# A change to a kernel

A Trainium2 kernel in Tile. Each change is traced through the code before it is run; then its result is given, and at the end why.

## The inputs

From the reference program:

~~~python
D_MODEL = 2048
BATCH = 1
SEQ = 256
DEPTH = 1
DN_HEADS = 16
DN_DK = 128
DN_DV = 128
DN_CONV = 4
DN_CHUNK = 64
DN_QK = DN_HEADS * DN_DK
DN_VW = DN_HEADS * DN_DV
MB_HEADS = 16
MB_HD = 128
MB_W = MB_HEADS * MB_HD
MB_BLOCK = 256
MB_TOPK = 3
MB_Q_CHUNK = 32
RP_BUCKETS = 32
RP_MAX_DIST = 1024
D_FF = 5632
NORM_EPS = 1e-6
N_ADA = 9
IN_SIZES = (2 * DN_QK + DN_VW, DN_VW, DN_HEADS, DN_HEADS, MB_W, MB_W, MB_W, D_MODEL, D_MODEL)
IN_WIDTH = 2 * DN_QK + 2 * DN_VW + 2 * DN_HEADS + 3 * MB_W + 2 * D_MODEL
kernel_name = "hybrid_deltanet_moba_macaron_adaln"
_drawn_inputs = setup_inputs
def setup_inputs(seed: int = 0) -> dict:
    key = jax.random.key(seed)
    ks = jax.random.split(key, 26)
    f32 = jnp.float32
    L, D = DEPTH, D_MODEL
    conv_ch = 2 * DN_QK + DN_VW
    def nrm(k, shape, scale):
        return jax.random.normal(k, shape, f32) * scale
    def gain(k, shape):
        return 1.0 + 0.02 * jax.random.normal(k, shape, f32)
    dt = jnp.exp(jax.random.uniform(ks[12], (L, DN_HEADS), f32, math.log(1e-3), math.log(1e-1)))
    return {
        "x": nrm(ks[0], (BATCH, SEQ, D), 1.0),
        "c": nrm(ks[1], (BATCH, D), 1.0),
        "ada_w": nrm(ks[2], (L, D, N_ADA * D), 0.5 * D ** -0.5),
        "ada_b": nrm(ks[3], (L, N_ADA * D), 0.01),
        "norm1_g": gain(ks[4], (L, D)),
        "ffn1_w1": nrm(ks[5], (L, D, D_FF), D ** -0.5),
        "ffn1_w3": nrm(ks[6], (L, D, D_FF), D ** -0.5),
        "ffn1_w2": nrm(ks[7], (L, D_FF, D), D_FF ** -0.5),
        "norm2_g": gain(ks[8], (L, D)),
        "w_in": nrm(ks[9], (L, D, IN_WIDTH), D ** -0.5),
        "dn_conv_w": nrm(ks[10], (L, DN_CONV, conv_ch), 0.5),
        "dn_a_log": jnp.log(jax.random.uniform(ks[11], (L, DN_HEADS), f32, 1.0, 16.0)),
        "dn_dt_bias": dt + jnp.log(-jnp.expm1(-dt)),
        "dn_norm_g": gain(ks[13], (L, DN_DV)),
        "mb_q_norm_g": gain(ks[14], (L, MB_HD)),
        "mb_k_norm_g": gain(ks[15], (L, MB_HD)),
        "rel_bias": nrm(ks[16], (RP_BUCKETS, MB_HEADS), 0.5),
        "w_proj_a": nrm(ks[17], (L, DN_VW, D), DN_VW ** -0.5),
        "w_proj_b": nrm(ks[18], (L, MB_W, D), MB_W ** -0.5),
        "w_out": nrm(ks[19], (L, D, D), D ** -0.5),
        "norm3_g": gain(ks[20], (L, D)),
        "ffn2_w1": nrm(ks[21], (L, D, D_FF), D ** -0.5),
        "ffn2_w3": nrm(ks[22], (L, D, D_FF), D ** -0.5),
        "ffn2_w2": nrm(ks[23], (L, D_FF, D), D_FF ** -0.5),
    }
def setup_inputs(seed=0):
    import zlib
    import numpy as np
    out = dict(_drawn_inputs(seed))
    spreads = {}
    factors = {'ada_b': 7.202,
     'norm1_g': 8.0,
     'norm2_g': 8.0,
     'dn_a_log': 2.775,
     'dn_norm_g': 25.187,
     'mb_q_norm_g': 23.262,
     'mb_k_norm_g': 21.681,
     'rel_bias': 3.817,
     'norm3_g': 30.344}
    for name, (base, spread) in spreads.items():
        noise = np.random.default_rng([zlib.crc32(name.encode()), seed]).standard_normal(out[name].shape)
        drawn = base * np.exp(spread * noise) if base else spread * noise
        out[name] = __import__('jax').numpy.asarray(drawn.astype(out[name].dtype))
    for name, factor in factors.items():
        out[name] = (out[name] * factor).astype(out[name].dtype)
    return out
~~~

## The kernel

This version passes the check below. Parts that the changes do not touch are left out, as marked.

~~~python
import functools
import math
import sys
from collections import deque
from contextlib import ExitStack
import numpy as np
import concourse.bass as bass
import concourse.tile as tile
from concourse import mybir
from concourse._compat import with_exitstack
F32 = mybir.dt.float32
F32R = mybir.dt.float32r
AF = mybir.ActivationFunctionType
ALU = mybir.AluOpType
AX = mybir.AxisListType
P = 128
D = 2048
T = 256
NT = T // P
KT = D // P
FF = 5632
FA = 32
HEADS = 16
HG = 4
NG = HEADS // HG
EPS = 1e-6
BUCKETS = 32
MAX_DIST = 1024
NEG = -3.0e38
HS = P * (P + 1)
PAGES = 57
LEAD = 3
DEBUG = False
RING = 8
ADA_AHEAD = 3
ORDER = (("dn", 0), ("dn", 1), ("dn", 2), ("dn", 3), ("mv", 0), ("qk", 0), ("qk", 1), ("mv", 1), ("qk", 2), ("qk", 3))
ADA_AT = 200
ADA_EVERY = 1.3
GATES_EVERY = 1.27
GATES_AT = 100
OPEN = 9
FINISH = 3
SOON = 2
BLOCKS = ((0, 2), (2, 6), (6, 10), (10, 16))
ADA_BLOCKS = ((0, 2), (2, 6), (6, 10), (10, 16))
W_MM = 0.2268
W_STEP = 12 * W_MM
W_H = 1.0
W_L = 1.2
RESERVE = 1.0
DMA_LAG = 5.0
DMA_ISSUE = 0.4
AHEAD_LAST = 4.0
ENDS = 4
RAMP = 6
SPARE = 10
SPARE_ON = 3
HEADS_ON = 2
MB = 6
MB_MIX = 5
MARGIN = 0.3
HEADS_WAIT = 32.0
CON = {}
_n = 0
for _name, _w in (("ident", P), ("tri", P), ("one0", 1), ("one1", 1), ("eye16", 256),
                  ("lv4", P), ("lv5", P), ("incl", P)):
    CON[_name] = (_n, _n + _w)
    _n += _w
CON_W = _n
def shape_constants():
    i = np.arange(P)[:, None]
    j = np.arange(P)[None, :]
    same = (i // 64) == (j // 64)
    con = np.zeros((P, CON_W), np.float32)
    def put(name, m):
        con[:, CON[name][0]:CON[name][1]] = m
    put("ident", i == j)
    put("tri", (i <= j) & same)
    put("one0", i < 64)
    put("one1", i >= 64)
    for s in (4, 5):
        b = 1 << s
        put(f"lv{s}", ((i // (2 * b)) == (j // (2 * b))) & ((i // b) % 2 == 0) & ((j // b) % 2 == 1))
    put("eye16", np.eye(16).reshape(1, 256))
    put("incl", (i <= j) & same)
    m = np.arange(3 * P)
    dist = 2 * P - 1 - m
    d = np.maximum(dist, 0)
    half = BUCKETS // 2
    ratio = np.log(np.maximum(d, 1).astype(np.float32) / np.float32(half)).astype(np.float32)
    large = half + (ratio / np.float32(math.log(MAX_DIST / half)) * np.float32(BUCKETS - half)).astype(np.int32)
    bucket = np.where(d < half, d, np.minimum(large, BUCKETS - 1))
    hot = ((np.arange(BUCKETS)[:, None] == bucket[None, :]) & (dist >= 0)[None, :]).astype(np.float32)
    past = np.broadcast_to(np.where(dist >= 0, 0.0, NEG), (HEADS, 3 * P)).astype(np.float32)
    return {"k_con": con, "k_hot": hot, "k_past": np.ascontiguousarray(past)}
class Unit:
    def __init__(self, steps, evac, hooks=None):
        self.steps = steps
        self.evac = evac
        self.after = hooks
        self.banks = {}
class Step:
    __slots__ = ("unit", "kt", "cols", "x", "first", "last", "load", "wh", "wl", "xs", "ready")
def size(ap):
    n = 1
    for d in ap.shape[1:]:
        n *= d
    return n
class Clock:
    def __init__(self):
        self.PE = self.ACT = self.DVE = self.POOL = self.SP = 0.0
        self.after = self.turn = 0.0
        self.count = 0
        self.wrote, self.read = {}, {}
        self.spent = {"PE": 0.0, "ACT": 0.0, "DVE": 0.0, "POOL": 0.0, "SP": 0.0}
    def begin(self):
        self.turn = 0.0
        self.spent = dict.fromkeys(self.spent, 0.0)
    def seen(self, log, name, eng):
        t, by = log.get(name, (0.0, eng))
        return t + ((0.0 if eng == "PE" else 0.05) if by == eng else 0.2 if by == "PE" else 0.13)
    def free(self, name, eng):
        return max(self.seen(self.wrote, name, eng), self.seen(self.read, name, eng))
    def same_place(self, new, old):
        for log in (self.wrote, self.read):
            if old in log:
                log[new] = log[old]
    def add(self, eng, op, args, kw):
        self.count += 1
        aps = [(k, a) for k, a in (*enumerate(args), *kw.items()) if isinstance(a, bass.AP)]
        outs = [a.tensor.name for k, a in aps if k in (0, "out", "accum_out")]
        ins = [a.tensor.name for k, a in aps if k not in (0, "out", "accum_out")]
        out = args[0] if args else kw["out"]
        n = size(out)
        ps = any(x.startswith("bk") for x in ins)
        each = sum(size(a) == 1 for k, a in aps if k not in (0, "out", "accum_out")) if n > 1 else 0
        lag = 0.0
        if op == "dma_start":
# ... lines 139 to 146 left out
        elif eng == "ACT":
            cost = (0.055 if ps else 0.1) + 0.09 * (each + ("accum_out" in kw)) + n / 1200
        else:
            cost = 0.35 + 0.17 * n if op == "tensor_tensor" else 0.12 + n / 1000
# ... lines 151 to 159 left out
        self.after = end + lag + 0.2
        self.turn = max(self.turn, self.after)
class Timed:
    def __init__(self, engine, clock, name):
        self.engine, self.clock, self.name = engine, clock, name
    def __getattr__(self, op):
        f = getattr(self.engine, op)
        def call(*args, **kw):
            r = f(*args, **kw)
            self.clock.add(self.name, op, args, kw)
            return r
        return call
class Side:
    __slots__ = ("gen", "ready", "begun")
    def __init__(self, gen, ready):
        self.gen, self.ready, self.begun = gen, ready, False
@with_exitstack
def tile_hybrid_layer(ctx: ExitStack, tc: tile.TileContext, A, out, dbg=None):
    nc = tc.nc
    PS = bass.MemoryType.PSUM
    sb = ctx.enter_context(tc.tile_pool(name="sb", bufs=1))
    psp = ctx.enter_context(tc.tile_pool(name="psp", bufs=1, space=PS))
    drp = ctx.enter_context(tc.tile_pool(name="drp", bufs=1, space=bass.MemoryType.DRAM))
    ctx.enter_context(tc.manual_schedule())
    clk = Clock()
    V, S, PE, G, SY = (Timed(e, clk, n) for e, n in ((nc.vector, "DVE"), (nc.scalar, "ACT"), (nc.tensor, "PE"), (nc.gpsimd, "POOL"), (nc.sync, "SP")))
# ... lines 186 to 188 left out
    def live():
        held[:] = [t for t in held if sys.getrefcount(t) > 3]
        return len(held)
    def nm(s):
        serial[0] += 1
        return f"{s}_{serial[0]}"
    def page(shape=(P, 512), dt=F32):
        t = sb.tile(list(shape), dt, name=nm("pg"), tag="page", bufs=PAGES)
        taken[0] += 1
        held.append(t)
        return t
    def small(w, what="sm"):
        return sb.tile([P, w], F32, name=nm(what), tag=f"sm{w}", bufs=6)
    def const(w, name):
        return sb.tile([P, w], F32, name=name, tag=name, bufs=1)
    banks = {"m": deque(range(8)), "s": deque()}
    def set_banks(n):
        while len(banks["m"]) > n:
            banks["s"].append(banks["m"].pop())
        while len(banks["m"]) < n:
            banks["m"].appendleft(banks["s"].popleft())
    def bank(of="m"):
        b = banks[of][0]
        banks[of].rotate(-1)
        t = psp.tile([P, 512], F32, name=nm("bk"), tag=f"bk{b}", bufs=1)
        clk.same_place(t.tensor.name, banks.get(b))
        banks[b] = t.tensor.name
        return t
    def sbank():
        return bank("s")
    set_banks(MB)
    def lay_out():
        const(192, "convT")
        const(32, "mhalf")
        ring_tile((P, 1024))
        ring_done()
        held.remove(page())
        for t in ("uh", "ul"):
            sb.tile([P, KT, T], F32R, name=nm(t), tag=t, bufs=1)
        for t in ("wh", "wl"):
            sb.tile([P, 1024], F32R, name=nm(t), tag=t, bufs=LEAD + 1)
    def bc(ap, shape):
        return ap.to_broadcast(list(shape))
    ring = {"out": 0, "next": 0}
    def ring_tile(shape):
        ring["out"] += 1
        return sb.tile(list(shape), F32, name=nm("ring"), tag="ring", bufs=RING)
    def ring_done():
        ring["out"] -= 1
# ... lines 238 to 240 left out
    def C(name):
        return con[:, CON[name][0]:CON[name][1]]
    def C4(name):
        return C(name)[:, None, :].to_broadcast([P, HG, P])
    ident = C("ident")
    vecT = const(P, "vecT")
    ones = sb.tile([P, P], F32R, name="ones", tag="ones", bufs=1)
    G.memset(vecT, 1.0)
    S.copy(ones, vecT)
    mhalf = const(32, "mhalf")
    V.memset(mhalf, -0.5)
    unit_col = const(1, "unit")
    V.memset(unit_col, 1.0)
    def rows(name, n):
        a = A[name]
        return bass.AP(tensor=a.tensor, offset=a.offset, ap=[[P, n], [1, P]])
    csil = const(KT, "csil")
    adab = const(P, "adab")
    COL = {}
    def cols(name):
        return vecT[:, COL[name][0]:COL[name][1]]
    def silu_c():
        cr = page((KT, P))
        S.dma_start(cr, rows("c", KT))
        pb = sbank()
        PE.transpose(pb[:, :KT], cr, ident[:KT, :KT])
        S.activation(csil, pb[:, :KT], AF.Silu)
    def early_params(names):
        first = not COL
        ab = None
        if first:
            ab = page((P, P))
            nc.sync.dma_start(ab, rows("ada_b", P))
        vec = page((P, P))
        lo = at = max([0] + [hi for _, hi in COL.values()])
        for name, n in names:
            nc.sync.dma_start(vec[at - lo:at - lo + n, :], rows(name, n))
            COL[name] = (at, at + n)
            at += n
        yield
        for t, to, n in ((ab, adab, P),) * first + ((vec, vecT[:, lo:at], at - lo),):
            pb = sbank()
            PE.transpose(pb[:, :n], t[:n, :], ident[:n, :n])
            V.tensor_copy(to[:, :n], pb[:, :n])
    convT = const(192, "convT")
    gqk = const(1, "gqk")
    alog = const(HEADS, "alog")
    dtb = const(HEADS, "dtb")
    shT = {}
    gnT = {}
    for s in (1, 2, 3):
        shT[s] = const(KT, f"sh{s}")
        gnT[s] = const(KT, f"gn{s}")
    hsum = const(8, "hsum")
    scr = drp.tile([HEADS, P, 3 * P], F32, name="scr", tag="scr")
    lsc = [drp.tile([HG * HS], F32, name=f"lsc{t}", tag=f"lsc{t}") for t in range(NT)]
    gsc = drp.tile([NT * HEADS, P], F32, name="gsc", tag="gsc")
    xsc = [drp.tile([2 * HG * HS], F32, name=f"xsc{t}", tag=f"xsc{t}") for t in range(NT)]
    hsp = drp.tile([P, NT, D], F32, name="hsp", tag="hsp")
    def v3(ap, n=HG):
        return ap.rearrange("p (h c) -> p h c", h=n)
    def heads_view(t, n=0):
        return bass.AP(tensor=t.tensor, offset=t.offset + n * HG * HS, ap=[[P, P], [HS, HG], [1, P]])
    def diag_view(t, n=0):
        return bass.AP(tensor=t.tensor, offset=t.offset + n * HG * HS, ap=[[16 * P + 16, 8 * HG], [P, 16], [1, 16]])
    def late_params():
        cw = [page((P, P)) for _ in range(2)]
        a = A["dn_conv_w"]
        for n in range(2):
            S.dma_start(cw[n][:96, :], bass.AP(tensor=a.tensor, offset=a.offset + n * 96 * P, ap=[[P, 96], [1, P]]))
        for t, n in ((alog, "dn_a_log"), (dtb, "dn_dt_bias")):
            a = A[n]
            S.dma_start(t, bass.AP(tensor=a.tensor, offset=a.offset, ap=[[0, P], [1, HEADS]]))
        yield clk.PE + 8.0
        zero = page()
        V.memset(zero, 0.0)
        V.scalar_tensor_tensor(gqk, cols("mb_q_norm_g"), float(P) ** -0.5, cols("mb_k_norm_g"), op0=ALU.mult, op1=ALU.mult)
        yield
        for t in xsc:
            for n in range(2):
                S.dma_start(heads_view(t, n), v3(zero))
        for n in range(2):
            b = sbank()
            PE.transpose(b[:, :96], cw[n][:96, :], ident[:96, :96])
            V.tensor_copy(convT[:, n * 96:n * 96 + 96], b[:, :96])
        hot = page((BUCKETS, 3 * P))
        past = page((HEADS, 3 * P))
        rb = page((BUCKETS, HEADS))
        S.dma_start(hot, A["k_hot"])
        S.dma_start(past, A["k_past"])
        S.dma_start(rb, A["rel_bias"])
        yield clk.PE + 12.0
        b = sbank()
        PE.matmul(b[:HEADS, :3 * P], rb, hot, start=True, stop=True)
        bv = page((HEADS, 3 * P))
        V.tensor_add(bv, b[:HEADS, :3 * P], past)
        yield
        S.dma_start(scr, bv[:, None, :].to_broadcast([HEADS, P, 3 * P]))
    stream = []
    def load_w(kt, cl):
        def load():
            t = ring_tile((P, 1024))
            (w0, c0), (w1, c1) = cl
            if w0 is w1 and c1 == c0 + 512:
                nc.sync.dma_start(t, w0[kt * P:(kt + 1) * P, c0:c0 + 1024])
            else:
                for c, (w, o) in enumerate(cl):
                    nc.sync.dma_start(t[:, c * 512:(c + 1) * 512], w[kt * P:(kt + 1) * P, o:o + 512])
            return t
        return load
    def load_block(q, kt, r, secs):
        def load():
            lo, hi = ADA_BLOCKS[q]
            w = (hi - lo) * P
            t = ring_tile((P, r, len(secs), w))
            if r == 1:
                o = secs[0] * D + lo * P
                a = A["ada_w"]
                nc.sync.dma_start(t[:, 0, :, :], bass.AP(tensor=a.tensor, offset=a.offset + kt * P * 9 * D + o,
                                                         ap=[[9 * D, P], [D, len(secs)], [1, w]]))
                return t
            for n, sec in enumerate(secs):
                o = sec * D + lo * P
                nc.sync.dma_start(t[:, :, n, :], A["ada_w"][kt * P:(kt + r) * P, o:o + w].rearrange("(k p) n -> p k n", p=P))
            return t
        return load
    class Load:
        def __init__(self, fn):
            self.fn, self.tile, self.at = fn, None, len(stream)
            stream.append(self)
        def get(self):
            while ring["next"] <= self.at:
                one_load()
            return self.tile
    def one_load():
        x = stream[ring["next"]]
        x.tile = x.fn()
        ring["next"] += 1
    def fill():
        keep = ADA_AHEAD if ada["gen"] is not None else 0
        while ring["next"] < len(stream) and ring["out"] < RING - keep:
            one_load()
    def split(st):
        raw = st.load.get()
        if len(own) > LEAD and own[-LEAD - 1] not in done:
            st.wh, st.wl = ([page((P, 512), F32R) for _ in range(2)] for _ in range(2))
            for c in range(2):
                S.copy(st.wh[c], raw[:, c * 512:(c + 1) * 512])
                V.tensor_sub(st.wl[c], raw[:, c * 512:(c + 1) * 512], st.wh[c].bitcast(F32))
        else:
            wh = sb.tile([P, 1024], F32R, name=nm("wh"), tag="wh", bufs=LEAD + 1)
            wl = sb.tile([P, 1024], F32R, name=nm("wl"), tag="wl", bufs=LEAD + 1)
            for t in (wh, wl):
                clk.read[t.tensor.name] = (done.get(own[-LEAD - 1], 0.0) if len(own) > LEAD else 0.0, "PE")
            own.append(made[0])
            S.copy(wh, raw)
            V.tensor_sub(wl, raw, wh.bitcast(F32))
            st.wh, st.wl = ([w[:, c * 512:(c + 1) * 512] for c in range(2)] for w in (wh, wl))
        st.ready = clk.after
        ring_done()
    def split_x(src):
        t = page((P, 512), F32R)
        S.copy(t[:, 0:T], src)
        V.tensor_sub(t[:, T:2 * T], src, t[:, 0:T].bitcast(F32))
        return t
    def seed(u, tt):
        for c in range(2):
            u.banks[tt, c] = b = bank()
            if u.seed:
                S.copy(b, u.seed(tt, c))
    def mm(st, tt, c, i):
        xs, w = st.xs[c], (st.wh, st.wl, st.wh)[i]
        clk.PE += W_MM
        nc.tensor.matmul(st.unit.banks[tt, c], xs[i == 2][:, tt * P:(tt + 1) * P], w[c],
                  start=st.first and i == 0 and not st.unit.seed, stop=st.last and i == 2, skip_group_check=bool(st.unit.seed))
    def mms(st, tt):
        if st.first:
            if (tt, 0) not in st.unit.banks:
                seed(st.unit, tt)
            for c in range(2):
                clk.PE = max(clk.PE, clk.free(st.unit.banks[tt, c].tensor.name, "PE"))
        if not st.xs:
            st.xs = st.x()
        clk.PE = max(clk.PE, st.ready)
        one = st.xs[0] is st.xs[1] and not st.last
# ... lines 426 to 431 left out
        for c in range(2):
            clk.wrote[st.unit.banks[tt, c].tensor.name] = (clk.PE, "PE")
    side = deque()
    def aside(gen):
        side.append(Side(gen, clk.turn))
    price = {}
    def pump(v, s, force=False):
        for n, x in enumerate(list(side)):
            while x.ready + MARGIN <= clk.PE:
# ... lines 441 to 445 left out
                clk.begin()
                x.begun, count, pages = True, clk.count, taken[0]
                try:
                    t = next(x.gen)
# ... lines 450 to 458 left out
    def drain(until=None):
        force = False
        while side and not (until and until()):
            clk.PE = max(clk.PE, min(x.ready for x in side) + MARGIN)
            n = clk.count
            pump(1e9, 1e9)
            if clk.count == n:
                clk.PE += 0.5
                pump(1e9, 1e9, force=force)
                force = clk.count == n
    ada = {"gen": None, "every": 1, "n": 0}
    def ada_turn():
        if ada["gen"] is not None:
            ada["n"] += 1
            if ada["n"] >= ada["every"]:
                ada["n"] -= ada["every"]
                try:
                    next(ada["gen"])
                except StopIteration:
                    ada["gen"] = None
    def ada_start(gen, every):
        ada_rest()
        ada.update(gen=gen, every=every, n=0)
    def ada_rest():
        while ada["gen"] is not None:
            ada["every"] = ada["n"] = 1
            ada_turn()
    def ada_load(sec, kt, half):
        t = ring_tile((P, 1024))
        o = sec * D + half * 1024
        nc.sync.dma_start(t, A["ada_w"][kt * P:(kt + 1) * P, o:o + 1024])
        return t
    def ada_add(acc, x, kt, fresh):
        if fresh:
            V.tensor_scalar(acc, x, csil[:, kt:kt + 1], None, op0=ALU.mult)
        else:
            V.scalar_tensor_tensor(acc, x, csil[:, kt:kt + 1], acc, op0=ALU.mult, op1=ALU.add)
    def ada_section(sec, bias=False, ahead=None):
        ahead = ADA_AHEAD
        acc = [page() for _ in range(4)]
        if bias:
            for n in range(4):
                o = sec * D + n * 512
# ... lines 502 to 504 left out
        for i in range(2 * KT + ahead):
            if i < 2 * KT:
                q.append(ada_load(sec, i // 2, i % 2))
            if i >= ahead:
                kt, half = (i - ahead) // 2, (i - ahead) % 2
                t = q.popleft()
                for n in range(2):
                    ada_add(acc[half * 2 + n], t[:, n * 512:(n + 1) * 512], kt, kt == 0 and not bias)
                ring_done()
            yield
        return acc
    def ada_sum(acc, lo, n, to, b):
        for j in range(n):
            PE.transpose(b[:, j * P:(j + 1) * P], acc[:, j * P:(j + 1) * P], ident)
        V.tensor_reduce(to[:, lo:lo + n], b[:, :n * P].rearrange("p (j q) -> p j q", j=n), axis=AX.X, op=ALU.add)
    def ada_close(s, sec, scale, lo=0, hi=KT):
        t = (gnT if scale else shT)[s][:, lo:hi]
        V.tensor_add(t, t, adab[:, sec * KT + lo:sec * KT + hi])
        if scale:
            V.scalar_tensor_tensor(t, t, 1.0, cols(f"norm{s}_g")[:, lo:hi], op0=ALU.add, op1=ALU.mult)
    def ada_vec(s, sec, scale):
        acc = yield from ada_section(sec)
        for n in range(4):
            ada_sum(acc[n], n * 4, 4, (gnT if scale else shT)[s], sbank())
            yield
        ada_close(s, sec, scale)
    grow = {}
    def ada_gate(s, sec, mul):
        acc = yield from ada_section(sec, bias=True)
        r = [page() for _ in range(4)]
        for n in range(4):
            hi, lo = page((P, 512), F32R), page((P, 512), F32R)
            S.copy(hi, acc[n])
            V.tensor_sub(lo, acc[n], hi.bitcast(F32))
            yield
            b = sbank()
            PE.matmul(b, ones, hi, start=True, stop=False)
            PE.matmul(b, ones, lo, start=False, stop=True)
            S.activation(r[n], b, AF.Copy, scale=mul)
            yield
        grow[s] = r
    def chain(*gens):
        for g in gens:
            yield from g
    def norm_sum(h, tt, n):
        junk = page()
        S.activation(junk, h[tt][n], AF.Square, accum_out=hsum[:, tt * 4 + n:tt * 4 + n + 1])
    def norm_ms(tt, n):
        ms = small(1, "ms")
        V.tensor_reduce(ms, hsum[:, tt * 4:tt * 4 + n], axis=AX.X, op=ALU.add)
        V.tensor_scalar(ms, ms, 1.0 / D, EPS, op0=ALU.mult, op1=ALU.add)
        return ms
    def norm_rs(tt, most=None):
        ms = norm_ms(tt, 4) if most is None else small(1, "ms")
        if most is not None:
            V.scalar_tensor_tensor(ms, hsum[:, tt * 4 + 3:tt * 4 + 4], 1.0 / D, most, op0=ALU.mult, op1=ALU.add)
        state["rs", tt] = rs = small(1, "rs")
        G.tensor_tensor(rs, ms, mhalf[:, :1], op=ALU.pow)
    def norm_begin():
        uh = sb.tile([P, KT, T], F32R, name=nm("uh"), tag="uh", bufs=1)
        ul = sb.tile([P, KT, T], F32R, name=nm("ul"), tag="ul", bufs=1)
        state["u"] = (uh, ul)
    xns = {}
    def norm_x(h, k2, tts=range(NT)):
        n, o = k2 // 2, (k2 % 2) * T
        if k2 not in xns:
            xns[k2] = page()
        for tt in tts:
            S.activation(xns[k2][:, tt * T:(tt + 1) * T], h[tt][n][:, o:o + T], AF.Copy, scale=state["rs", tt])
    def norm_turn(k2, get, tts=range(NT)):
        b, xn = get(), xns[k2]
        for kk in range(2):
            for tt in tts:
                PE.transpose(b[:, kk * T + tt * P:kk * T + (tt + 1) * P], xn[:, tt * T + kk * P:tt * T + (kk + 1) * P], ident)
        return b
    def norm_part(s, k2, get, tts=range(NT), on_v=False, turn=True):
        uh, ul = state["u"]
        b = norm_turn(k2, get, tts) if turn else get()
        kt, lo, hi = k2 * 2, tts[0] * P, (tts[-1] + 1) * P
        t = page((P, 2, T))
        def one(to, kk, v):
            sh, gn = (x[s][:, kt + kk:kt + kk + 1] for x in (shT, gnT))
            if v:
                V.tensor_scalar(to[:, kk, lo:hi], b[:, kk * T + lo:kk * T + hi], gn, sh, op0=ALU.mult, op1=ALU.add)
            else:
                S.activation(to[:, kk, lo:hi], b[:, kk * T + lo:kk * T + hi], AF.Identity, bias=sh, scale=gn)
# ... lines 591 to 595 left out
        def rest():
            if on_v:
                for kk in range(2):
                    one(t, kk, True)
            V.tensor_sub(ul[:, kt:kt + 2, lo:hi], t[:, :, lo:hi], uh[:, kt:kt + 2, lo:hi].bitcast(F32))
# ... lines 601 to 608 left out
        def sums(tt, n):
            norm_sum(state["h"], tt, n)
        def end_0(tt):
            h = box["h"] = state["h"]
            norm_rs(tt, box.pop(tt))
            for k2 in range(2):
                norm_x(h, k2, (tt,))
        def most(tt):
            sums(tt, 2)
            box[tt] = norm_ms(tt, 3)
        def first_0():
            norm_begin()
            norm_part(s, 0, sbank, (0,), True)()
        def first_1():
            box["part"] = norm_part(s, 1, sbank, (0,), True)
        def second():
            most(1)
            sums(1, 3)
            box.pop("part")()
            end_0(1)
        def more(j):
            if j + 1 < KT // 2:
                norm_x(box["h"], j + 1)
            norm_part(s, j, sbank)
# ... lines 633 to 643 left out
    def unit(cl, kts, x, evac, before=None, tail=None, seed=None):
        u = Unit([], evac)
        u.seed = seed
        u.before, u.tail, u.at = before, tail, nsteps[0]
# ... lines 648 to 660 left out
    def program():
        return [st for u in units for st in u.steps]
# ... lines 663 to 666 left out
    def ramp():
        more = {}
        for at, u in ((u.at + len(u.steps) - u.ends, u) for u in units if u.ends > 2):
            for n in range(RAMP):
                more[at - RAMP + n + 1] = n + 1
        return more
    def split_to(n):
        steps = program()
        while made[0] < min(n, len(steps)):
            split(steps[made[0]])
            made[0] += 1
# ... lines 678 to 724 left out
                                clk.wrote[u.banks[tt, c].tensor.name] = (clk.PE, "PE")
# ... lines 726 to 749 left out
    def gated(which, c, after):
        def piece(u, tt, cc):
            if which not in grow:
                ada_rest()
            n = c * 2 + cc
            h = state["h"][tt][n]
            t = page()
            V.tensor_mul(t, u.banks[tt, cc], grow[which][n])
            V.tensor_add(h, h, t)
            if after:
                after(tt, n)
        return piece
    def both(piece):
        return lambda u, tt: [piece(u, tt, cc) for cc in range(2)]
    def square(tt, n):
        def late():
            norm_sum(state["h"], tt, n)
            yield
        if n < 2:
            aside(late())
    def ffn(which, w1, w3, w2, begin, after, opening=None):
        gT = {}
        def x_u(kt):
            def f():
                x = (state["u"][0][:, kt, :], state["u"][1][:, kt, :])
                return (x, x)
            return f
        def x_g(kt, c):
            def f():
                drain(lambda: kt // 2 in gT)
                o = kt % 2
                g = gT.pop(kt // 2) if c and o else gT[kt // 2]
                x = (g[0][:, o, :], g[1][:, o, :])
                return (x, x)
            return f
# ... lines 785 to 798 left out
        def up_evac(n):
            g = []
            def evac(u, tt):
                sg = page()
                S.activation(sg, u.banks[tt, 0], AF.Silu)
                gt = page()
                V.tensor_mul(gt, u.banks[tt, 1], sg)
                g.append(gt)
                if tt:
                    aside(to_T(n, g))
            return evac
        part = {}
        def part_evac(n, q):
            if q == len(BLOCKS) - 1:
                return up_evac(n)
            def evac(u, tt):
                for c in range(2):
                    if q == 0:
                        part[n, tt, c] = page()
                    S.copy(part[n, tt, c], u.banks[tt, c])
            return evac
        def part_seed(n, q):
            if q == 0:
                return None
            if q == len(BLOCKS) - 1:
                return lambda tt, c: part.pop((n, tt, c))
            return lambda tt, c: part[n, tt, c]
# ... lines 826 to 831 left out
                def add():
                    while which not in grow:
                        yield
                    for tt, cc in list(ys):
                        t = ys.pop((tt, cc))
                        n = c * 2 + cc
                        V.tensor_mul(t, t, grow[which][n])
                        V.tensor_add(state["h"][tt][n], state["h"][tt][n], t)
                        yield
# ... lines 841 to 857 left out
    W_IN = A["w_in"]
# ... lines 859 to 865 left out
    def x_u(kt):
        def f():
            x = (state["u"][0][:, kt, :], state["u"][1][:, kt, :])
            return (x, x)
        return f
    def heads_params():
# ... lines 872 to 900 left out
        W = NT * HEADS
# ... lines 902 to 904 left out
        V.tensor_scalar(be, be, 0.5, 0.5, op0=ALU.mult, op1=ALU.add)
# ... lines 906 to 910 left out
        S.activation(e, e, AF.Exp, scale=-1.0)
# ... lines 912 to 915 left out
        V.tensor_scalar(z, e, 2.0, None, op0=ALU.add)
# ... lines 917 to 924 left out
        V.scalar_tensor_tensor(acc, acc, 1.0, z, op0=ALU.add, op1=ALU.mult)
        V.tensor_scalar(x, x, 0.0, None, op0=ALU.max)
        V.scalar_tensor_tensor(acc, acc, 2.0, x, op0=ALU.mult, op1=ALU.add)
# ... lines 928 to 949 left out
        V.tensor_scalar(beh, be, 0.5, None, op0=ALU.mult)
# ... lines 951 to 958 left out
    def h4(name, tt, g):
        o = tt * HEADS + g * HG
        return dn[name][:, o:o + HG][:, :, None].to_broadcast([P, HG, P])
    def h1(name, tt, h):
        o = tt * HEADS + h
        return dn[name][:, o:o + 1]
    def dn_front(g, raws):
        xT = {}
        ss = sb.tile([P, 16], F32, name=nm("ssq"), tag="ssq", bufs=3)
        def conv(X, p):
# ... lines 969 to 975 left out
            S.copy(raw, b)
            def tap(j, hh):
                w = j * 48 + sec * HEADS + g * HG + 2 * p + hh
                return convT[:, w:w + 1]
# ... lines 980 to 990 left out
        def gate1(X, p):
            th = page()
            S.activation(th, xT[X, p], AF.Tanh, scale=0.5)
            return th
        def gate2(X, p, th):
            V.scalar_tensor_tensor(xT[X, p], th, 1.0, xT[X, p], op0=ALU.add, op1=ALU.mult)
        def sums(X, tt):
            b = sbank()
            for h in range(HG):
                PE.transpose(b[:, h * P:(h + 1) * P], xT[X, h // 2][:, (h % 2) * T + tt * P:(h % 2) * T + (tt + 1) * P], ident)
            if X == "k":
                t = page()
                S.copy(t, b)
                xT["t", tt] = t
            junk = page()
            for h in range(HG):
                o = (8 if X == "q" else 0) + tt * HG + h
                S.activation(junk[:, h * P:(h + 1) * P], b[:, h * P:(h + 1) * P], AF.Square, accum_out=ss[:, o:o + 1])
# ... lines 1009 to 1023 left out
        V.tensor_scalar(ss, ss, 0.25, EPS, op0=ALU.mult, op1=ALU.add)
        r = sb.tile([P, 16], F32, name=nm("rkq"), tag="rkq", bufs=3)
# ... lines 1026 to 1029 left out
        rk = sb.tile([P, 16], F32, name=nm("rk"), tag="rk", bufs=3)
# ... lines 1031 to 1033 left out
        sc = sb.tile([P, 32], F32, name=nm("dsc"), tag="dsc", bufs=3)
        sc4 = sc.rearrange("p (n t h) -> p n t h", n=4, t=NT)
        rk3 = rk[:, 0:8].rearrange("p (t h) -> p t h", t=NT)
        def of(name):
            return dn[name].rearrange("p (t n) -> p t n", t=NT)[:, :, g * HG:(g + 1) * HG]
# ... lines 1039 to 1049 left out
    def dn_blocks(g):
        R = [dn.setdefault(("r", g, tt), {}) for tt in range(NT)]
# ... lines 1052 to 1059 left out
        X = xz[0:64, 0:256].rearrange("p (i j) -> p i j", i=16)
        Z = xz[0:64, 256:512].rearrange("p (i j) -> p i j", i=16)
        G.tensor_copy(xz[0:64, 0:256], C("eye16")[0:64, :])
        yield
        for j in range(15):
# ... lines 1065 to 1068 left out
            if j % 3 == 2:
                yield
        S.copy(Z, X.rearrange("p i j -> p j i"))
        yield
        for tt in range(NT):
# ... lines 1074 to 1082 left out
    def dn_tile(g, tt):
        xT, sc = dn["x", g], dn["sc", g]
        R = dn.setdefault(("r", g, tt), {})
        def back(X):
            b = sbank()
            for h in range(HG):
                PE.transpose(b[:, h * P:(h + 1) * P], xT[X, h // 2][:, (h % 2) * T + tt * P:(h % 2) * T + (tt + 1) * P], ident)
            return b
        def mm4(lhs, rhs):
            b = sbank()
            for h in range(HG):
                PE.matmul(b[:, h * P:(h + 1) * P], lhs(h), rhs(h), start=True, stop=True)
            return b
        def blk(t):
            return lambda h: t[:, h * P:(h + 1) * P]
        def feat(X):
            return lambda h: xT[X, h // 2][:, (h % 2) * T + tt * P:(h % 2) * T + (tt + 1) * P]
        def s4(n):
            return sc[:, n, tt, :][:, :, None].to_broadcast([P, HG, P])
        gr = page()
        o = (tt * HEADS + g * HG) * P
        S.dma_start(gr, bass.AP(tensor=gsc.tensor, offset=gsc.offset + o, ap=[[0, P], [1, HG * P]]))
        kt = xT.pop(("t", tt))
        kbe = page()
        V.tensor_tensor(v3(kbe), v3(kt), s4(2), op=ALU.mult)
# ... lines 1108 to 1111 left out
        eR = page()
        S.activation(eR, gr, AF.Exp)
        dec = page()
        for h in range(HG):
            S.activation(dec[:, h * P:(h + 1) * P], gr[:, h * P:(h + 1) * P], AF.Abs, bias=h1("ngc", tt, g * HG + h))
        S.activation(dec, dec, AF.Exp, scale=-1.0)
        gr = None
        yield
# ... lines 1120 to 1128 left out
        L = page()
# ... lines 1130 to 1139 left out
        V.tensor_tensor(at, b, dec, op=ALU.mult)
        yield
        b = back("v")
        vb = page()
        V.tensor_tensor(v3(vb), v3(b), s4(3), op=ALU.mult)
# ... lines 1145 to 1149 left out
        X, Z = R.pop("X"), R.pop("Z")
        for s in (4, 5):
            b = mm4(blk(L), blk(Z))
            Y = page()
# ... lines 1154 to 1158 left out
            if s < 5:
# ... lines 1160 to 1162 left out
                X = page()
                S.copy(X, b)
                yield
        b = mm4(blk(kbe), blk(Z))
        for p in range(2):
            S.copy(wq[p][:, :, 64:192], b[:, p * T:(p + 1) * T].rearrange("p (h c) -> p h c", h=2))
        yield
        b = mm4(blk(Z), blk(vb))
        R["u"] = u = page()
        S.copy(u, b)
        R["ready"] = clk.after
    def dn_scan(g):
        rk = dn["rk", g]
        state_t = None
        for tt in range(NT):
            while "ready" not in dn.get(("r", g, tt), ()):
                yield
            R = dn["r", g, tt]
            yield R["ready"]
            o, vn = page(), R["u"]
            for ch in range(2):
                r0, r1 = ch * 64, ch * 64 + 64
                w0 = 64 - r0
                if state_t is not None:
                    b = sbank()
                    for h in range(HG):
                        PE.matmul(b[:, h * P:(h + 1) * P], R["wq"][h // 2][:, h % 2, ch * P:(ch + 1) * P],
                                  state_t[:, h * P:(h + 1) * P], start=True, stop=True)
                    V.tensor_sub(vn[r0:r1, :], vn[r0:r1, :], b[w0:w0 + 64, :])
                    S.copy(o[r0:r1, :], b[r0:r1, :])
                    yield
                if not (tt == 1 and ch == 1):
                    b = sbank()
                    for h in range(HG):
                        PE.matmul(b[:, h * P:(h + 1) * P], R["kd"][r0:r1, h * P:(h + 1) * P], vn[r0:r1, h * P:(h + 1) * P],
                                  start=True, stop=True)
                    if state_t is None:
                        state_t = page()
                        V.tensor_copy(state_t, b)
                    else:
                        for h in range(HG):
                            e = dn["tot"][:, ch * NT * HEADS + tt * HEADS + g * HG + h:][:, 0:1]
                            V.scalar_tensor_tensor(state_t[:, h * P:(h + 1) * P], state_t[:, h * P:(h + 1) * P], e,
                                                   b[:, h * P:(h + 1) * P], op0=ALU.mult, op1=ALU.add)
                    yield
            b = sbank()
            for h in range(HG):
                PE.matmul(b[:, h * P:(h + 1) * P], R["at"][:, h * P:(h + 1) * P], vn[:, h * P:(h + 1) * P], start=True, stop=True)
            lo = 0 if tt else 64
            V.tensor_add(o[lo:, :], b[lo:, :], o[lo:, :])
            if tt == 0:
                S.copy(o[0:64, :], b[0:64, :])
            dn["r", g, tt] = None
            dn.pop(("x", g), None)
            aside(dn_back(g, tt, o, rk))
            R = vn = None
    def dn_back(g, tt, o, rk):
        ss = small(4, "so")
        for h in range(HG):
            junk = page((P, P))
            S.activation(junk, o[:, h * P:(h + 1) * P], AF.Square, accum_out=ss[:, h:h + 1])
        yield
        s = rk[:, 8 + tt * HG:8 + (tt + 1) * HG]
# ... lines 1226 to 1232 left out
        V.scalar_tensor_tensor(a, a, 0.5, s, op0=ALU.mult, op1=ALU.mult)
# ... lines 1234 to 1250 left out
    def evac_qk(g):
        def evac(u, tt):
            r = raws_of.setdefault(g, {"q": [], "k": [], "v": [], "z": []})
            for c, X in enumerate("qk"):
                t = page()
                S.copy(t, u.banks[tt, c])
                r[X].append(t)
        return evac
    def evac_vz(g):
        def evac(u, tt):
            r = raws_of[g]
            t = page()
            S.copy(t, u.banks[tt, 0])
            r["v"].append(t)
            t = page()
            S.activation(t, u.banks[tt, 1], AF.Tanh, scale=0.5)
            V.scalar_tensor_tensor(t, t, 1.0, u.banks[tt, 1], op0=ALU.add, op1=ALU.mult)
            r["z"].append(t)
            if tt:
                aside(dn_front(g, raws_of.pop(g)))
        return evac
    mv = {}
    def evac_mv(c):
        def evac(u, tt):
            for cc in range(2):
                t = page()
                S.copy(t, u.banks[tt, cc])
                mv[c * 2 + cc, tt] = t
        return evac
    def evac_mqk(g):
        r = {"q": [], "k": []}
        def evac(u, tt):
            for c, X in enumerate("qk"):
                t = page()
                S.copy(t, u.banks[tt, c])
                r[X].append(t)
            if tt:
                aside(mb_group(g, r))
        return evac
    def mb_group(g, raws):
        ss = sb.tile([P, 16], F32, name=nm("mss"), tag="mss", bufs=2)
        for n, X in enumerate("qk"):
            for tt in range(NT):
                junk = page()
                for h in range(HG):
                    o = n * 8 + tt * HG + h
                    S.activation(junk[:, h * P:(h + 1) * P], raws[X][tt][:, h * P:(h + 1) * P], AF.Square, accum_out=ss[:, o:o + 1])
                yield
        V.tensor_scalar(ss, ss, 1.0 / P, EPS, op0=ALU.mult, op1=ALU.add)
        r = sb.tile([P, 16], F32, name=nm("mr"), tag="mr", bufs=2)
        G.tensor_tensor(r, ss, mhalf[:, :16], op=ALU.pow)
        yield
        xT = {}
        for n, X in enumerate("qk"):
            for tt in range(NT):
                t = raws[X][tt]
                sc = r[:, n * 8 + tt * HG:n * 8 + (tt + 1) * HG][:, :, None].to_broadcast([P, HG, P])
                V.tensor_tensor(v3(t), v3(t), sc, op=ALU.mult)
            yield
            for p in range(2):
                b = sbank()
                for hh in range(2):
                    for tt in range(NT):
                        o = (2 * p + hh) * P
                        PE.transpose(b[:, hh * T + tt * P:hh * T + (tt + 1) * P], raws[X][tt][:, o:o + P], ident)
                x = page()
                if X == "q":
                    S.activation(x, b, AF.Copy, scale=gqk[:, 0:1])
                else:
                    S.copy(x, b)
                xT[X, p] = x
                yield
        raws.clear()
        done = []
        for h in range(HG):
            while h - len(done) >= HEADS_ON:
                yield
            aside(mb_head(g, h, xT, done))
            yield clk.PE + 6.0
        while len(done) < HG:
            yield
        for tt in range(NT):
            del mv[g, tt]
        flags["mb"] += 1
    def mb_head(g, h, xT, done):
        bz = page((P, 3 * P))
        src = scr[g * HG + h]
        for o, w, to in ((P - 1, 2 * P, 0), (2 * P - 1, P, 2 * P)):
            S.dma_start(bz[:, to:to + w], bass.AP(tensor=src.tensor, offset=src.offset + o, ap=[[3 * P - 1, P], [1, w]]))
        yield
        q = xT["q", h // 2][:, (h % 2) * T:(h % 2 + 1) * T]
        k = xT["k", h // 2][:, (h % 2) * T:(h % 2 + 1) * T]
        b = sbank()
        PE.matmul(b[:, 0:T], q[:, P:T], k, start=True, stop=True)
        PE.matmul(b[:, T:T + P], q[:, 0:P], k[:, 0:P], start=True, stop=True)
        lg = page((P, 3 * P))
        V.tensor_add(lg, b[:, :3 * P], bz)
        mx = small(2, "mx")
        V.tensor_reduce(mx[:, 0:1], lg[:, 0:T], axis=AX.X, op=ALU.max)
        V.tensor_reduce(mx[:, 1:2], lg[:, T:], axis=AX.X, op=ALU.max)
        V.tensor_scalar(mx, mx, -1.0, None, op0=ALU.mult)
        yield
        sm = small(2, "smx")
        S.activation(lg[:, 0:T], lg[:, 0:T], AF.Exp, bias=mx[:, 0:1], accum_out=sm[:, 0:1])
        S.activation(lg[:, T:], lg[:, T:], AF.Exp, bias=mx[:, 1:2], accum_out=sm[:, 1:2])
        yield
        V.reciprocal(sm, sm)
        V.tensor_scalar(lg[:, 0:T], lg[:, 0:T], sm[:, 0:1], None, op0=ALU.mult)
        V.tensor_scalar(lg[:, T:], lg[:, T:], sm[:, 1:2], None, op0=ALU.mult)
        yield
        b = sbank()
        for to, frm in ((0, 2 * P), (P, 0), (2 * P, P)):
            PE.transpose(b[:, to:to + P], lg[:, frm:frm + P], ident)
        pT = page((P, 3 * P))
        S.copy(pT, b[:, :3 * P])
        yield
        b = sbank()
        PE.matmul(b[:, 0:T], mv[g, 0][:, h * P:(h + 1) * P], pT[:, 0:T], start=True, stop=False, skip_group_check=True)
        PE.matmul(b[:, P:T], mv[g, 1][:, h * P:(h + 1) * P], pT[:, T:], start=False, stop=True, skip_group_check=True)
        if h % 2 == 0:
            y_b[g * 2 + h // 2] = page((P, 2, T))
        V.tensor_copy(y_b[g * 2 + h // 2][:, h % 2, :], b[:, 0:T])
        done.append(h)
        yield
    merged = {}
    mergT = {}
    def x_proj(y, last):
        def x(kt):
            box = {}
            def f():
                t = box["t"]
                xu = (state["u"][0][:, kt, :], state["u"][1][:, kt, :])
                return (xu, (t[:, 0:T], t[:, T:]))
            def prep():
                box["t"] = split_x((y.pop(kt // 2) if last and kt % 2 else y[kt // 2])[:, kt % 2, :])
            f.prep = prep
            return f
        return x
    def x_m(kt, last):
        box = {}
        def f():
            t = box["t"]
            x = (t[:, 0:T], t[:, T:])
            return (x, x)
        def prep():
            drain(lambda: kt // 2 in mergT)
            box["t"] = split_x((mergT.pop(kt // 2) if last and kt % 2 else mergT[kt // 2])[:, kt % 2, :])
        f.prep = prep
        return f
# ... lines 1400 to 1426 left out
    def mixer():
# ... lines 1428 to 1432 left out
            def spill(n):
                SY.dma_start(hsp[:, n // 4, n % 4 * 512:(n % 4 + 1) * 512], h[n // 4][n % 4])
                h[n // 4][n % 4] = None
            for n in range(8):
                hooks.setdefault(mix_at[0] + 4 + n, []).append(lambda n=n: spill(n))
            def params(gen):
                clk.turn = clk.PE
                aside(gen())
# ... lines 1441 to 1444 left out
        def u_dn(g):
            u = unit([(W_IN, g * 512), (W_IN, oK + g * 512)], ks, x_u, evac_qk(g), before=[begin] if g == 0 else None)
            if g == 0:
                norm(2, units[-2], u)
            unit([(W_IN, oV + g * 512), (W_IN, oZ + g * 512)], ks, x_u, evac_vz(g))
        def u_mv(c):
            unit([(W_IN, oMV + c * 1024), (W_IN, oMV + c * 1024 + 512)], ks, x_u, evac_mv(c))
        def u_mqk(g):
            unit([(W_IN, oMQ + g * 512), (W_IN, oMK + g * 512)], ks, x_u, evac_mqk(g))
        for f, n in ORDER:
            {"dn": u_dn, "mv": u_mv, "qk": u_mqk}[f](n)
        hooks.setdefault(mix_at[0] + ADA_AT, []).append(
            lambda: ada_start(chain(ada_vec(3, 6, False), ada_vec(3, 7, True), ada_gate(2, 5, 1.0)), ADA_EVERY))
        def need_dn():
            drain(lambda: flags["dn"] == NG)
        def need_mb():
            drain(lambda: flags["mb"] == NG)
        def reload_h():
            state["h"] = [[page() for _ in range(4)] for _ in range(NT)]
            for tt in range(NT):
                for n in range(4):
                    nc.sync.dma_start(state["h"][tt][n], hsp[:, tt, n * 512:(n + 1) * 512])
# ... lines 1467 to 1475 left out
        at, lo = nsteps[0], len(stream)
# ... lines 1477 to 1504 left out
        order = [(max(at, at + n - LEAD), 0, n, x) for n, x in enumerate(mine)] + [(w, 1, n, x) for n, (w, x) in enumerate(when)]
# ... lines 1506 to 1522 left out
    def ada_load_blocks(q):
        lo, hi = ADA_BLOCKS[q]
        w = (hi - lo) * P
        r = max(1, 512 // w)
        xs = []
        for kt in range(0, KT, r):
            for secs in (((0, 1),) if 2 * w <= 1024 else ((0,), (1,))):
                x = Load(load_block(q, kt, r, secs))
                x.key = (q, kt, r, secs)
                xs.append(x)
        return xs
# ... lines 1534 to 1571 left out
    def start():
# ... lines 1573 to 1585 left out
        for i, x in enumerate(blocks[0]):
# ... lines 1587 to 1596 left out
            for k in range(r):
                col = csil[:, kt + k:kt + k + 1]
                for j in range(m):
                    PE.matmul(b[:, j:j + 1], t[:, k, 0, j * P:(j + 1) * P], col, start=kt + k == 0 and j == 0,
                              stop=kt + k == KT - 1, skip_group_check=True)
                ada_add(acc, t[:, k, 1, :], kt + k, kt + k == 0)
            ring_done()
# ... lines 1604 to 1619 left out
    def gates():
        ada_start(chain(ada_gate(1, 2, 0.5), ada_vec(2, 3, False), ada_vec(2, 4, True)), GATES_EVERY)
    def start2():
        grow.pop(2)
        set_banks(MB)
        ada_start(ada_gate(3, 8, 0.5), 3.5)
    def finish(tt, n):
        nc.sync.dma_start(out[tt * P:(tt + 1) * P, n * 512:(n + 1) * 512], state["h"][tt][n])
# ... lines 1628 to 1634 left out
_SHAPES = {
# ... lines 1636 to 1641 left out
def kernel(**inputs):
# ... lines 1643 to 1650 left out
    A = {k[3:]: nc.dram_tensor(k, v.shape, mybir.dt.from_np(v.dtype), kind="ExternalInput").ap() for k, v in arrays.items()}
    out = nc.dram_tensor("out", (T, D), F32, kind="ExternalOutput").ap()
# ... lines 1653 to 1657 left out
~~~

## The check

Each version is built for the chip and then run in the instruction-level simulator with its race detector on. The run must end, and the outputs must be finite and agree with the reference within bounds. A version can fail by a data race, a semaphore race, a deadlock, NaN or inf, wrong values, a read of memory that it has not written, or a refusal by the build. The simulator fills memory that was never written with NaN and refuses most reads of bytes that still belong to an earlier tile. Tile gives a tile its slot at its first write; tiles of one tag take their slots in the order in which the code first writes them, while other ready work may be reordered; a deadlock over slots is found when the kernel is built. The race detector takes semaphore waits and drains, with what follows from them, as order. Queue order serves between TensorE's matmuls and transposes, except in the row-tile case below; on another engine it does not order a compute instruction's write after an earlier compute instruction's read, whatever the distance. It also counts as data races, when nothing orders them, two engines on one PSUM bank and 32-partition quadrant, reads included; two matmuls from different row tiles of one tiling mode into one bank and quadrant; and two Pool instructions in which different Q7 cores both read or both write the same 16 partitions, the cores being counted from each operand's start partition. A wait on an engine's compute instruction covers its earlier compute instructions. Most reads of SBUF or PSUM bytes last written under another tensor's name are refused, padding included.

## Change 1, to the kernel above

~~~diff
--- before.py
+++ after.py
@@ -292,7 +292,7 @@
         shT[s] = const(KT, f"sh{s}")
         gnT[s] = const(KT, f"gn{s}")
     hsum = const(8, "hsum")
-    scr = drp.tile([HEADS, P, 3 * P], F32, name="scr", tag="scr")
+    scr = drp.tile([HEADS, 3 * P], F32, name="scr", tag="scr")
     lsc = [drp.tile([HG * HS], F32, name=f"lsc{t}", tag=f"lsc{t}") for t in range(NT)]
     gsc = drp.tile([NT * HEADS, P], F32, name="gsc", tag="gsc")
     xsc = [drp.tile([2 * HG * HS], F32, name=f"xsc{t}", tag=f"xsc{t}") for t in range(NT)]
@@ -335,7 +335,7 @@
         bv = page((HEADS, 3 * P))
         V.tensor_add(bv, b[:HEADS, :3 * P], past)
         yield
-        S.dma_start(scr, bv[:, None, :].to_broadcast([HEADS, P, 3 * P]))
+        S.dma_start(scr, bv)
     stream = []
     def load_w(kt, cl):
         def load():
@@ -1336,7 +1336,7 @@
         bz = page((P, 3 * P))
         src = scr[g * HG + h]
         for o, w, to in ((P - 1, 2 * P, 0), (2 * P - 1, P, 2 * P)):
-            S.dma_start(bz[:, to:to + w], bass.AP(tensor=src.tensor, offset=src.offset + o, ap=[[3 * P - 1, P], [1, w]]))
+            S.dma_start(bz[:, to:to + w], bass.AP(tensor=src.tensor, offset=src.offset + o, ap=[[-1, P], [1, w]]))
         yield
         q = xT["q", h // 2][:, (h % 2) * T:(h % 2 + 1) * T]
         k = xT["k", h // 2][:, (h % 2) * T:(h % 2 + 1) * T]
~~~

### Trace

1. The diff, hunk by hunk.
 - `scr`: the DRAM tile shrinks from [16, 128, 384] to [16, 384] fp32, with the same name and tag.
 - `late_params`: the write becomes `S.dma_start(scr, bv)` with no broadcast dimension. It touches the `bv` page, [16, 384].
 - `mb_head`: both loads into `bz` change the source partition step from `3 * P - 1` = 383 to -1. The starts 127 and 255, the widths 256 and 128, and the destinations stay.

2. The write. `bv` is `page((HEADS, 3 * P))`, 16 partitions by 384 columns. `V.tensor_add(bv, b[:HEADS, :3 * P], past)` fills all of it before the yield. Source and destination are both [16, 384] fp32 with a contiguous last dimension, and a DMA from SBUF to DRAM without a cast is legal on the ACT queue. All 6144 elements of `scr` are written, so none stays NaN.

3. Old addresses. Element (p, j) of the first load read head base + 127 + 383p + j = base + 384p + (127 - p + j). That is copy p, column 127 - p + j. Every copy held the same row of `bv`, so the value was bv[head, 127 - p + j].

4. New addresses. `src = scr[g * HG + h]` is a row of 384, with offset 384·head. Element (p, j) is base + 127 - p + j.
 - p = 0: columns 127..382.
 - p = 64: columns 63..318.
 - p = 127: columns 0..255.
 The second load uses 255 - p + j.
 - p = 0: columns 255..382.
 - p = 64: columns 191..318.
 - p = 127: columns 128..255.
 Each value equals that of step 3.

5. Does a read leave the tensor or the head's row? Head 0 has its lowest element at 0 + 127 - 127 = 0. Head 15 has base 5760 and its highest element is 5760 + 382 = 6142, below 6144. No read crosses into another head, and none goes below zero.

6. Bias meaning. `dist = 2 * P - 1 - m`. At m = 127 - p + j, dist is 128 + p - j, the distance of query 128 + p from key j. At m = 255 - p + j it is p - j, query p in the first tile. `lg` puts queries 128..255 in its first 256 columns and queries 0..127 in the rest, so both blocks match.

7. Is the negative step a legal operand? It is dimension 0 on the DRAM side. The SBUF side is `bz[:, to:to + w]`, with dimension 0 as plain partitions. The last dimension of both sides is contiguous, so each partition is a run of 1024 or 512 bytes. The count is 128 on both sides, and a 128 outer dimension is spread over 16 engines. Overlapping source rows are allowed, as the Trainium skill's DMA page permits a repeated source and forbids only repeated destinations. The skill does not say how a DRAM step below zero is treated, so that part stays a residual risk and not a printed fault.

8. Does the read still wait for the write? Both go through the tile `scr`; the pattern is built from `src.tensor`, the same tensor as before. Even a tracker that took only first and last addresses would see 127..255 for the first load of head 0, inside the written range 0..6143. The second load's first and last addresses are both 255, also inside. The order thus rests on the DMA's completion semaphore, as the DMA page requires for a dependent DMA.

9. Lifetimes. `bv` is read by the one DMA and released through its completion; the shorter transfer frees it sooner. `scr` is written once and only read afterwards, so no write follows a read in the printed code. `bz` keeps its shape and tag, and columns 0..383 are filled by 256 + 128.

10. Does the cost model change the instruction order? `size(out)` for the write falls from 49152 to 384. The cost lines of `add` are left out, as are parts of `pump`. The write is the generator's last action, so its own next turn is not delayed. Any shift would be in ACT time or in the wrote time of `scr`, and the page demand of 57 slots is unchanged. Small reorderings remain possible but show no cycle.

11. Weighing. Values, bounds, initialisation and ordering agree. The riskiest access is `ap=[[-1, P], [1, w]]`: it is closed for address by step 5 (0..6142 within 6144) and for value by step 4. What remains is a refusal of a negative DRAM step or a shift in the hidden schedule. The forecast is a pass.

Verdict before the run: it passes the check (chance of passing: 75 in 100).

### Result

The version was refused by the build.

~~~text
ValueError: I-12483: neuron-cc cannot compile the DMA traced at kernel.py:168. Its source access pattern on scr_96 is [[-1, 128], [1, 256]] ([step, count] in elements, after Bass reshaped it to match the other side), starting at element 127. Dim 0 has a step of -1, and only a later dim may step backwards through DRAM. Issue one DMA for each step of dim 0, or copy in forward order and reorder afterwards (a matmul with a flipped identity reverses the partitions of finite values).
  line 1655, in kernel: r = _run(nc, [arrays], core_ids=[0])
~~~

## Trying a fix

The message refuses the source pattern [[-1, 128], [1, 256]] on scr_96, starting at element 127: dim 0 steps by -1 through DRAM. It is the first load into `bz` of head 0 in `mb_head`. The change replaced its step 383 by -1. The second load, start 255 and width 128, has the same slip. Row p needs columns 127 - p + j, so a forward load must bring row 127 - p first: start 0, step 1, and start 128 for the second. The partitions must then be reversed before the logits are used. A matmul with a flipped identity, accumulated with the q-k products, does both in one bank. `incl` and `tri` hold equal masks, so `incl` can share the columns of `tri` and leave its own to the flip, with `CON_W` still 898.

~~~diff
--- before.py
+++ after.py
@@ -64,8 +64,9 @@
 _n = 0
 for _name, _w in (("ident", P), ("tri", P), ("one0", 1), ("one1", 1), ("eye16", 256),
-                  ("lv4", P), ("lv5", P), ("incl", P)):
+                  ("lv4", P), ("lv5", P), ("flip", P)):
     CON[_name] = (_n, _n + _w)
     _n += _w
 CON_W = _n
+CON["incl"] = CON["tri"]
 def shape_constants():
     i = np.arange(P)[:, None]
@@ -83,5 +84,5 @@
         put(f"lv{s}", ((i // (2 * b)) == (j // (2 * b))) & ((i // b) % 2 == 0) & ((j // b) % 2 == 1))
     put("eye16", np.eye(16).reshape(1, 256))
-    put("incl", (i <= j) & same)
+    put("flip", i + j == P - 1)
     m = np.arange(3 * P)
     dist = 2 * P - 1 - m
@@ -1336,14 +1337,15 @@
         bz = page((P, 3 * P))
         src = scr[g * HG + h]
-        for o, w, to in ((P - 1, 2 * P, 0), (2 * P - 1, P, 2 * P)):
-            S.dma_start(bz[:, to:to + w], bass.AP(tensor=src.tensor, offset=src.offset + o, ap=[[-1, P], [1, w]]))
+        for o, w, to in ((0, 2 * P, 0), (P, P, 2 * P)):
+            S.dma_start(bz[:, to:to + w], bass.AP(tensor=src.tensor, offset=src.offset + o, ap=[[1, P], [1, w]]))
         yield
         q = xT["q", h // 2][:, (h % 2) * T:(h % 2 + 1) * T]
         k = xT["k", h // 2][:, (h % 2) * T:(h % 2 + 1) * T]
         b = sbank()
-        PE.matmul(b[:, 0:T], q[:, P:T], k, start=True, stop=True)
-        PE.matmul(b[:, T:T + P], q[:, 0:P], k[:, 0:P], start=True, stop=True)
+        PE.matmul(b[:, :3 * P], C("flip"), bz, start=True, stop=False, skip_group_check=True)
+        PE.matmul(b[:, 0:T], q[:, P:T], k, start=False, stop=True, skip_group_check=True)
+        PE.matmul(b[:, T:T + P], q[:, 0:P], k[:, 0:P], start=False, stop=True, skip_group_check=True)
         lg = page((P, 3 * P))
-        V.tensor_add(lg, b[:, :3 * P], bz)
+        V.tensor_copy(lg, b[:, :3 * P])
         mx = small(2, "mx")
         V.tensor_reduce(mx[:, 0:1], lg[:, 0:T], axis=AX.X, op=ALU.max)
~~~

Both DRAM loads now step forward, with columns 0..382 of 384, and the flip restores row p. The first matmul opens all 384 columns and the next two add on 256 and 128 of them. The -3.0e38 entries stay finite. No tile grows. Risks are a left-out use of `incl` or `con` that relies on separate masks, a changed order from the cost model, and rounding. None looks likely. Chance of passing: 83 in 100.

The patched version passed the check.

The run confirms that the forward loads build and that the flipped sums stay within bounds; the patched version was not run on a chip. It cures the fault and keeps the single row per head. It gives up an overlap: the q-k products now queue behind a matmul that waits for `bz`. Reversing the partitions is one of the two ways that the message names; the other, one DMA for each step of dim 0, needs no flip. Sharing `incl` relied on left-out uses.

## Why change 1 failed

The rule comes from the build's message: dim 0 of a DMA's source pattern may not step backwards through DRAM, whatever the addresses; a later dim may. Before the change the 128 copies protected these loads. With 384 elements per copy, the step `3 * P - 1` = 383 went forward in memory while moving one column backward in the row.

On a chip. The build refuses this version, so no program exists and nothing reaches a chip.

The trace in hindsight. Step 7 reached the right operand and left it open: "so that part stays a residual risk and not a printed fault". It tested the last dimension, the counts and the repeated source, none of which bears on the sign of dim 0. Step 11 then made a pass of it, although correct addresses (steps 4 and 5) say nothing about whether the build takes the pattern.

The printed code held a clue: the kernel wrote 128 copies of each row to DRAM, where addresses alone would have allowed one row and a step of -1. Asking what the copies bought gives a positive step in dim 0. That suggests the limit without proving it, and the patched version shows that one row per head can serve too.

The numbers of steps 3 to 6, 8 and 10 recount correctly.

To carry over. Whenever a change gives a DMA a new pattern through DRAM, check the sign of the step in dim 0 as well as the addresses: this build refuses a backward dim 0 through DRAM. Where the change removes repeated rows, ask what the copies made possible before calling them redundant.
